# A change to a kernel

A Trainium2 kernel in Tile for eight cores. Each change is traced through the code before it is run; then its result is given, and at the end why.

## The inputs

From the reference program:

~~~python
D_MODEL = 1024
BATCH = 1
SEQ = 1024
DEPTH = 1
N_META = 16
D_MIX = D_MODEL
EPS = 1e-6
DIFF_HEADS = 4
DIFF_QK_DIM = 64
DIFF_V_DIM = 2 * DIFF_QK_DIM
DIFF_WIDTH = DIFF_HEADS * DIFF_V_DIM
ATTN_BLOCK = 128
REL_BUCKETS = 32
REL_MAX_DIST = 128
HGRN_HEADS = 4
HGRN_EXPAND = 128
HGRN_WIDTH = D_MIX - DIFF_WIDTH
HGRN_HEAD_V = HGRN_WIDTH // HGRN_HEADS
HGRN_KDIM = HGRN_HEADS * HGRN_EXPAND
HGRN_CHUNK = 16
COL_SIZES = [DIFF_HEADS * 2 * DIFF_QK_DIM,
             DIFF_HEADS * 2 * DIFF_QK_DIM,
             DIFF_WIDTH,
             HGRN_KDIM,
             HGRN_KDIM,
             HGRN_WIDTH,
             HGRN_WIDTH]
IN_COLS = sum(COL_SIZES)
SPLITS = [int(s) for s in np.cumsum(COL_SIZES)[:-1]]
D_FF = 2816
CONV_WIDTH = 3
kernel_name = "hymba_diffattn_hgrn2_convffn_layer"
_drawn_inputs = setup_float32
def setup_float32(seed: int = 0) -> dict:
    key = jax.random.key(0)
    ks = jax.random.split(key, 17)
    f32 = jnp.float32
    def nrm(k, shape, s):
        return jax.random.normal(k, shape, f32) * s
    def gain(k, shape):
        return 1.0 + 0.02 * jax.random.normal(k, shape, f32)
    return {
        "x": nrm(ks[0], (BATCH, SEQ, D_MODEL), 1.0),
        "meta_tokens": nrm(ks[1], (N_META, D_MODEL), 1.0),
        "rel_bias_table": nrm(ks[2], (REL_BUCKETS, DIFF_HEADS), 0.5),
        "hgrn_lb_logits": nrm(ks[3], (DEPTH + 1, HGRN_KDIM), 0.1),
        "ln_mix_pre": gain(ks[4], (DEPTH, D_MODEL)),
        "ln_mix_post": gain(ks[5], (DEPTH, D_MODEL)),
        "w_in": nrm(ks[6], (DEPTH, D_MODEL, IN_COLS), D_MODEL ** -0.5),
        "diff_lambda": nrm(ks[7], (DEPTH, 4, DIFF_QK_DIM), 0.1),
        "diff_subln": gain(ks[8], (DEPTH, DIFF_V_DIM)),
        "hgrn_gnorm": gain(ks[9], (DEPTH, HGRN_HEAD_V)),
        "w_out": nrm(ks[10], (DEPTH, D_MIX, D_MODEL), D_MIX ** -0.5),
        "ln_ffn_pre": gain(ks[11], (DEPTH, D_MODEL)),
        "ln_ffn_post": gain(ks[12], (DEPTH, D_MODEL)),
        "w_ffn_up": nrm(ks[13], (DEPTH, D_MODEL, 2 * D_FF), D_MODEL ** -0.5),
        "ffn_conv_w": nrm(ks[14], (DEPTH, CONV_WIDTH, 2 * D_FF), CONV_WIDTH ** -0.5),
        "ffn_conv_b": nrm(ks[15], (DEPTH, 2 * D_FF), 0.01),
        "w_ffn_down": nrm(ks[16], (DEPTH, D_FF, D_MODEL), D_FF ** -0.5),
    }
def setup_float32(seed=0):
    import zlib
    import numpy as np
    out = dict(_drawn_inputs(seed))
    spreads = {}
    factors = {'ln_mix_post': 3.299,
     'diff_subln': 4.154,
     'hgrn_gnorm': 5.17,
     'ln_ffn_pre': 3.39,
     'ln_ffn_post': 4.999,
     'ffn_conv_b': 6.939}
    for name, (base, spread) in spreads.items():
        noise = np.random.default_rng([zlib.crc32(name.encode()), seed]).standard_normal(out[name].shape)
        drawn = base * np.exp(spread * noise) if base else spread * noise
        out[name] = __import__('jax').numpy.asarray(drawn.astype(out[name].dtype))
    for name, factor in factors.items():
        out[name] = (out[name] * factor).astype(out[name].dtype)
    return out
def setup_inputs():
    return {k: jnp.asarray(v).astype(jnp.bfloat16) for k, v in setup_float32(0).items()}
~~~

## The kernel

This version passes the check below. Parts that the changes do not touch are left out, as marked.

~~~python
import math
import ml_dtypes
import numpy as np
import concourse.bass as bass
import concourse.tile as tile
from concourse import mybir
from concourse.replica_groups import get_cc_xor_peer_info
BF = mybir.dt.bfloat16
F32 = mybir.dt.float32
I16 = mybir.dt.int16
A = mybir.AluOpType
AF = mybir.ActivationFunctionType
AX = mybir.AxisListType
D = 1024
KT = 8
NM = 16
SEQ = 1024
L = NM + SEQ
FF = 2816
FS = 384
EPS = 1e-6
LAM_INIT = 0.2
CL = 40.0
GROUPS = [list(range(8))]
ORDER = """
hank wl pk:0 pl z1:0 z1:1 lower_bound2 z1a:0 z1a:1 lam2 rbo z2p:0 z2p:1 pq eka:0 z2:0 z3:0 z3a:0 z2:1 z2k:0 zqm z3:1 z3a:1 zq z2k:1 pi mg z4k:0 z4q:0 z3d rc z4k:1 kb:0 kb:1 z4q:1 ei em wl2 pk:1 ro qd ekm pg k2 ekb:1 z0 ekb:0 eka:1 eg k1 ekb:1 rm:7:1 k3 rm:6:0 k1 rm:5:1 pt0 pv:0 rm:7:1 rm:4:0 xoc rm:6:0 rm:5:1 eg sg pv:1 rm:4:0 rm:7:0 mm pv:2 rm:7:0 rm:5:0 rm:6:1 mm rm:4:1 rm:5:0 pv:3 mh rm:6:1 rm:0:0 rm:4:1 rm:1:0 pt0 mr:1 sg z0 pu mh mr:1 rm:0:0 ev sc:0 mr:1 rm:1:0 vtt qb chain:0 vtt mq chain:1 mq rm:3:0 rm:3:0 ms:1 sc:1 sp:1:0 rm:2:0 chain:2 sc:2 sp:1:3 vx ms:1 chain:3 sp:1:5 rm:2:0 pvs:1 sp:1:0 sg sp:1:2 sc:3 sp:1:1 sp:1:3 se sp:1:5 sp:1:2 mr:0 sp:1:1 k4 mr:0 hb mr:0 po sp:1:6 sp:1:4 ms:0 sp:1:6 wsc:0 hb o1 sp:0:1 sp:0:2 sp:1:4 wsc:1 vx o1 sp:0:0 pvm:1:0 ms:0 sp:0:3 sp:0:1 o1 sp:0:0 sp:0:2 pvm:1:1 pvs:0 o2 pvm:0:0 sp:0:3 pvm:0:1 pvm:0:2 pvm:0:3 o2 o2v sp:1:7 on:0:0 on:0:1 pvm:1:2 pvm:1:3 pvm:1:4 pvm:1:5 pvm:1:6 ot:0:1 o3 on:0:0 ot:0:0 sp:1:7 pvm:1:7 wm:1 ot:0:1 on:1:0 ot:0:0 ht on:1:0 ot:1:0 ht on:1:1 ot:1:0 ot:1:1 sa:0 ot:1:1 sa:1 wm:2 wh:0
"""
def input_shard_spec():
    return {}
def _consts():
    ident = np.eye(128, dtype=np.float32).astype(ml_dtypes.bfloat16)
    anti = np.eye(128, dtype=np.float32)[::-1].copy().astype(ml_dtypes.bfloat16)
    d = np.arange(384) - 127
    n = np.maximum(d, 0)
    nf = np.maximum(n, 1).astype(np.float32)
    large = 16 + (np.log(nf / np.float32(16)) / np.float32(math.log(8)) * np.float32(16)).astype(np.int32)
    bucket = np.where(n < 16, n, np.minimum(large, 31))
    oneh = np.zeros((33, 384), np.float32)
    for x in range(384):
        if d[x] < 0:
            oneh[32, x] = -1e30
        else:
            oneh[bucket[x], x] += 1.0
            oneh[31, x] -= 1.0
    oneh = oneh.astype(ml_dtypes.bfloat16)
    leaf = np.triu(np.ones((128, 128), np.int16))
    core = np.zeros((8, 128, 4), np.float32)
    for c in range(8):
        core[c, :, 0] = float(c % 2 == 0)
        core[c, :, 1] = float(c % 2 == 1)
        core[c, :, 2] = float(c < 4)
        core[c, :, 3] = float(c >= 4)
    return ident, anti, oneh, leaf, core
def kernel(tc, ins, outs):
    nc = tc.nc
    V, S, P, T = nc.vector, nc.scalar, nc.gpsimd, nc.tensor
    ident_np, anti_np, oneh_np, leaf_np, core_np = _consts()
    c_ident = nc.inline_tensor(ident_np, name="c_ident")
    c_anti = nc.inline_tensor(anti_np, name="c_anti")
    c_oneh = nc.inline_tensor(oneh_np, name="c_oneh")
    c_leaf = nc.inline_tensor(leaf_np, name="c_leaf")
    c_core = nc.inline_tensor(core_np, name="c_core")
    ET = mybir.EngineType
    pid = nc.partition_id([ET.PE, ET.DVE, ET.Pool])
    head = pid // 2
    par = pid % 2
    fs0 = pid * 256 + pid * 3 // 4 * 128
    fsr = [2 * r + r * 3 // 4 for r in range(8)]
    own = par * 512 + NM
    oth = par * -512 + (NM + 512)
    x2 = ins["x"][0]
    w_in = ins["w_in"][0].rearrange("(k p) c -> p k c", p=128)
    wo_src = ins["w_out"][0].rearrange("(k p) c -> p k c", p=128)
    wu_src = ins["w_ffn_up"][0].rearrange("(k p) c -> p k c", p=128)
    wd_in = ins["w_ffn_down"][0]
    out2 = outs[0][0]
    with (
        tc.sbuf_pool(name="sb", bufs=1) as sb,
        tc.psum_pool(name="psb", bufs=1) as psb,
        tc.tile_pool(name="dr", bufs=1, space=bass.MemoryType.DRAM) as dr,
        tc.manual_schedule(),
    ):
        free = [1]
        def bank_free(*b):
            free[:0] = b
        def bank_take(*b):
            for i in b:
                free.remove(i)
        def bk(i, name):
            return psb.tile([128, 512], F32, name=name, tag=f"b{i}")
        def bkh(i, name):
            return psb.tile([128, 1024], BF, name=name, tag=f"b{i}")
        def nxt():
            b = free.pop(0)
            free.append(b)
            return b
        def ab(name):
            return bk(nxt(), name)
        def abh(name):
            return bkh(nxt(), name)
        def st(shape, dt, name):
            return pool[-1].tile(shape, dt, name=name)
        pool = [sb]
        rS = st([128, 8, 128], BF, "rS")
        rH = st([128, 8, 66], BF, "rH")
        rA = [st([128, 8, n], BF, f"rA{n}") for n in (66, 64)]
        KP = ((0, 1, 0), (1, 1, 0), (2, 2, 0), (4, 4, 0), (0, 4, 1), (4, 4, 1))
        KX = {(c, k0 + k): (i, k) for i, (k0, n, c) in enumerate(KP) for k in range(n)}
        rX = [st([128, 8, n, 64], BF, f"rX{i}") for i, (_, n, _) in enumerate(KP)]
        rG = [[st([128, 8, 64], BF, f"rG{j}{c}") for c in range(2)] for j in range(3)]
        rO = [st([128, 8, 512], BF, f"rO{j}") for j in range(2)]
        rR = st([128, 8, 128], BF, "rR")
        va_x = st([128, 8, 129], BF, "va_x")
        shared = [va_x[:], rR[:], rS[:], rH[:], *[r[:] for r in rA], *[r[:] for r in rX], *[r[:] for q in rG for r in q], *[r[:] for r in rO]]
        ident = st([128, 128], BF, "ident")
        anti = st([128, 128], BF, "anti")
        oneh = st([33, 384], BF, "oneh")
        leaf = st([128, 128], I16, "leaf")
        core = st([128, 4], F32, "core")
        vec1 = st([8, 128], BF, "vec1")
        vec2 = st([4, 128], BF, "vec2")
        vec = st([48, 128], BF, "vec")
        tabx = st([33, 1], BF, "tabx")
        lamv = st([128, 4, 64], BF, "lamv")
        wo = st([128, KT, D], BF, "wo")
        wu = st([128, KT, 2 * FS], BF, "wu")
        xo = st([128, KT, 130], BF, "xo")
        phase_a = tc.sbuf_pool(name="pa", bufs=1)
        pool.append(phase_a.__enter__())
        xT = st([128, KT, L], BF, "xT")
        wf = st([128, KT, 128], BF, "wf")
        wq = st([128, KT, 128], BF, "wq")
        wi = st([128, KT, 128], BF, "wi")
        wg = st([128, KT, 128], BF, "wg")
        wqk = st([128, KT, 128], BF, "wqk")
        wv = st([128, KT, 128], BF, "wv")
        xm = st([16, D], BF, "xm")
        S.dma_start(out=vec1[:], in_=ins["ln_mix_pre"][0].rearrange("(k p) -> k p", p=128))
        S.dma_start(out=ident[:], in_=c_ident[:, :])
        S.dma_start(out=xm[:], in_=ins["meta_tokens"][:, :])
        S.preload_act_table_set("natural_log_exp_and_others")
        SY = nc.sync
        def ldx(k):
            SY.dma_start(out=xT[:, k, NM:L], in_=x2[:, k * 128:(k + 1) * 128], transpose=True)
        for k in range(KT):
            ldx(k)
        spid = SY.partition_id()
        shead = spid // 2
        sfs0 = spid * 256 + spid * 3 // 4 * 128
        for ks in (slice(4, 8),):
            SY.dma_start(out=wqk[:, ks, 0:64], in_=w_in[:, ks, bass.ds(spid * 64, 64)])
            SY.dma_start(out=wqk[:, ks, 64:128], in_=w_in[:, ks, bass.ds(512 + spid * 64, 64)])
        SY.dma_start(out=wq[:], in_=w_in[:, :, bass.ds(1536 + shead * 128, 128)])
        SY.dma_start(out=wi[:], in_=w_in[:, :, bass.ds(2560 + shead * 128, 128)])
        SY.dma_start(out=wv[:], in_=w_in[:, :, bass.ds(1024 + shead * 128, 128)])
        SY.dma_start(out=wg[:], in_=w_in[:, :, bass.ds(3072 + shead * 128, 128)])
        def ldp(out, src):
            P.dma_start(out=out, in_=src)
        TH = NM + 512
        onesr = st([128, TH], BF, "onesr")
        ones = sb.tile([128, 128], BF, name="ones")
        V.memset(ones[:], 1.0)
        V.memset(onesr[:], 1.0)
        V.memset(tabx[:], 1.0)
        V.memset(vec[:], 0.0)
        ldp(wf[:], w_in[:, :, bass.ds(2048 + head * 128, 128)])
        ldp(oneh[:], c_oneh[:, :])
        ldp(tabx[0:32, :], ins["rel_bias_table"][:, bass.ds(head, 1)])
        ldp(vec2[0:2, :], ins["hgrn_lb_logits"][:, bass.ds(head * 128, 128)])
        ldp(vec2[2:3, :], ins["hgrn_gnorm"][:, :])
        ldp(vec2[3:4, :], ins["diff_subln"][:, :])
        ldp(core[:], c_core[bass.ds(pid, 1), :, :].rearrange("a p c -> (a p) c"))
        ldp(lamv[:].rearrange("p a b -> p (a b)"), ins["diff_lambda"][0].rearrange("a b -> (a b)").partition_broadcast(128))
        onef = st([1, 1], BF, "onef")
        V.memset(onef[:], 1.0)
        epsc = sb.tile([128, 1], F32, name="epsc")
        V.memset(epsc[:], EPS)
        Ab = st([128, 4, 128], BF, "Ab")
        warm = bk(0, "warm")
        for i in range(4):
            T.matmul(warm[:], ones[:], onesr[:, 0:512], start=True, stop=True)
        Am = st([16, 16], BF, "Am")
        stH = st([128, 8, 66], BF, "stH")
        stA = [st([128, 8, n], BF, f"stA{n}") for n in (66, 64)]
        qT = st([128, L], BF, "qT")
        kT = st([128, L], BF, "kT")
        va_m = st([16, 129], BF, "va_m")
        vown = st([128, 4, 129], BF, "vown")
        rn = st([128, 1], F32, "rn")
        rno = st([128, 4], F32, "rno")
        mxp = st([128, 3, 8], F32, "mxp")
        V.memset(Am[:], 0.0)
        V.memset(va_m[:], 1.0)
        V.memset(mxp[:], -3e38)
        V.memset(rn[:], 0.0)
        P.memset(qT[64:128, :], 0.0)
        P.memset(kT[64:128, :], 0.0)
        P.memset(kT[64:65, :], 1.0)
        P.memset(Ab[:], 0.0)
        for q in range(2):
            ldp(wqk[:, 0:4, 64 * q:64 * q + 64], w_in[:, 0:4, bass.ds(512 * q + pid * 64, 64)])
        P.memset(stH[:], 0.0)
        V.memset(vown[:, :, 128:129], 1.0)
        with tc.collective(replica_groups=GROUPS, shared_outs=shared, sems=23) as cc:
            sems = list(cc.sems)
            def send_ag(dst, src, pat="R p f -> S p R f"):
                s = sems.pop()
                cc.remote_dma_broadcast_einops(dst, src, remote_sem=s, repeat=pat)
                cc.wait_inc(s, 16, acquire=[dst])
            def send_aa(dst, src):
                s = sems.pop()
                cc.remote_dma_broadcast_einops(dst, src, remote_sem=s, rearrange="R p S f -> S p R f")
                cc.wait_inc(s, 16, acquire=[dst])
            X = {}
            vt1 = sb.tile([128, 8], F32, name="vt1")
            pv = bkh(4, "pv")
            T.transpose(pv[:, 0:8], vec1[:, :], ident[0:8, 0:8])
            V.tensor_copy(vt1[:], pv[:, 0:8])
            for k in range(KT):
                T.transpose(pv[:, 16 + k * 16:16 + (k + 1) * 16], xm[:, k * 128:(k + 1) * 128], ident[0:16, 0:16])
            V.tensor_copy(xT[:, :, 0:NM], pv[:, 16:144].rearrange("p (k t) -> p k t", t=16))
            vt2 = sb.tile([128, 4], F32, name="vt2")
            lbt = st([128, 4], F32, "lbt")
            lb = lbt[:, 2:3]
            def lower_bound():
                pv2 = X["pv2"]
                V.tensor_copy(vt2[:], pv2[:, 0:4])
                V.tensor_tensor(lbt[:, 0:1], vt2[:, 1:2], vt2[:, 0:1], A.subtract)
                V.tensor_scalar(lbt[:, 0:1], lbt[:, 0:1], CL, -CL, A.min, A.max)
            def lower_bound2():
                S.activation(lbt[:, 1:2], lbt[:, 0:1], AF.Exp)
                S.activation(ls[:, 2:4], ls[:, 0:2], AF.Exp)
                V.tensor_scalar(lbt[:, 1:2], lbt[:, 1:2], 1.0, None, A.add)
                V.reciprocal(lbt[:, 2:3], lbt[:, 1:2])
                V.tensor_tensor(lbt[:, 3:4], lbt[:, 2:3], core[:, 0:1], A.mult)
# ... lines 236 to 238 left out
            def lam():
                lv = lamv[:].rearrange("p (a b) c -> p a b c", b=2)
                V.tensor_tensor(lt[:], lv[:, :, 0, :], lv[:, :, 1, :], A.mult)
                V.tensor_reduce(ls[:, 0:2], lt[:], axis=AX.X, op=A.add)
            def lam2():
                V.tensor_tensor(ls[:, 4:5], ls[:, 3:4], ls[:, 2:3], A.subtract)
                V.tensor_scalar(ls[:, 4:5], ls[:, 4:5], -LAM_INIT, None, A.add)
                V.scalar_tensor_tensor(fm[:], ls[:, 4:5], core[:, 1:2], core[:, 0:1], A.mult, A.add)
# ... lines 247 to 252 left out
            for k in range(KT):
                sq = pool[-1].tile([128, L], BF, name="sq", tag="sq", bufs=4)
# ... lines 255 to 285 left out
                if k < 5 or k == 7:
# ... lines 287 to 289 left out
                    if k == 7:
                        s56 = pool[-1].tile([128, L], BF, name="sq", tag="sq", bufs=4)
# ... lines 292 to 309 left out
            G = st([128, TH], F32, "G")
# ... lines 311 to 313 left out
            EQ = st([128, TH], BF, "EQ")
            EK = st([128, TH], BF, "EK")
# ... lines 316 to 319 left out
            QX = st([128, 16, 4, 32], BF, "QX")
# ... lines 321 to 347 left out
            vt = sb.tile([128, 48], F32, name="vt")
            sub8 = sb.tile([128, 1], F32, name="sub8")
            pt = {}
            def tp():
                return pool[-1].tile([128, 128], F32, name="Tp", tag="Tp", bufs=5)
            def proj_own(dst, w):
                for k in range(KT):
                    T.matmul(dst[:], w[:, k, :], xg[:, k, bass.ds(own, 512)], start=k == 0, stop=k == KT - 1)
            def meta(w, m0):
                for k in range(KT):
                    T.matmul(mb[:, m0:m0 + 16], w[:, k, :], xg[:, k, 0:NM], start=k == 0, stop=k == KT - 1,
                             skip_group_check=True)
            def pl():
                T.matmul(psq[1][:], ones[:], sq7[:, 0:512], start=False, stop=True)
            def mg():
                meta(wqk, 64)
                meta(wg, 48)
                for w, c0 in ((wi, 96), (wv, 224)):
                    for k in range(KT):
                        T.matmul(mb[0:16, c0:c0 + 128], xg[:, k, 0:NM], w[:, k, :], start=k == 0, stop=k == KT - 1,
                                 skip_group_check=True)
                T.matmul(mb[0:16, 80:81], rb[:, 0:16], onef[:], start=True, stop=True, skip_group_check=True)
                for b in range(4):
                    T.matmul(mb[:, 81 + b:82 + b], rb[:, NM + b * 128:NM + (b + 1) * 128], onef[:], start=True, stop=True,
                             skip_group_check=True)
            HS = (slice(0, NM + 256), slice(NM + 256, TH))
            HX = (slice(NM, NM + 256), slice(NM + 256, TH))
            def z1(h):
                a, x = HS[h], HX[h]
                V.tensor_tensor(zf[:, x], pf[:, h * 256:h * 256 + 256], rown[:, x], A.mult)
                if h == 0:
                    V.tensor_tensor(zf[:, 0:NM], mb[:, 16:32], rown[:, 0:NM], A.mult)
                V.tensor_scalar(zf[:, a], zf[:, a], -CL, None, A.max)
            def z1a(h):
                a, x = HS[h], HX[h]
                S.activation(ef[:, a], zf[:, a], AF.Exp, scale=-1.0)
                S.activation(l1[:, x], ef[:, x], AF.Ln, bias=1.0)
                S.activation(lf[:, x], ef[:, x], AF.Ln, bias=1.0, scale=lb)
                if h == 0:
                    S.activation(l1[:, 0:NM], ef[:, 0:NM], AF.Ln, bias=1.0, scale=core[:, 0:1])
                    S.activation(lf[:, 0:NM], ef[:, 0:NM], AF.Ln, bias=1.0, scale=lbt[:, 3:4])
            def z2(h):
                a = HS[h]
                V.tensor_tensor_scan(G[:, a], lf[:, a], l1[:, a], 0.0 if h == 0 else G[:, NM + 255:NM + 256], A.add, A.subtract)
            def z2p(h):
                a = HS[h]
                P.tensor_tensor(kk[:, a], lf[:, a], l1[:, a], A.subtract)
            def z2k(h):
                a = HS[h]
                S.activation(kk[:, a], kk[:, a], AF.Exp)
                S.activation(kk[:, a], kk[:, a], AF.Identity, bias=-1.0)
            def z3(h):
                a, x = HS[h], HX[h]
                V.tensor_tensor(Dl[:, x].rearrange("p (c t) -> p c t", t=32), Gc[:, 8 * h:8 * h + 8, :],
                                Gc[:, 8 * h:8 * h + 8, 15:16].to_broadcast([128, 8, 32]), A.subtract)
                if h == 0:
                    V.tensor_scalar(Dl[:, 0:NM], G[:, 0:NM], G[:, 7:8], None, A.subtract)
            def z3a(h):
                a = HS[h]
                S.activation(EK[:, a], Dl[:, a], AF.Exp, scale=-1.0)
                S.activation(EQ[:, a], Dl[:, a], AF.Exp)
            def hank():
                pbk = X["pbk"]
                vrow = st([1, 384], BF, "vrow")
                V.tensor_copy(vrow[:], pbk[0:1, 0:384])
                vdr = dr.tile([1, 384], BF, name="vdr")
                P.dma_start(out=vdr[:], in_=vrow[:])
                va_ = vdr[:]
                SY.dma_start(out=hk[:], in_=bass.AP(tensor=va_.tensor, offset=va_.offset, ap=[[1, 128], [1, 256]]))
            def wl():
                for k in range(0, KT, 2):
                    k_ = (k + 4) % 8
# ... lines 420 to 429 left out
            Gm = Gc[:, :, 15]
            def z3d():
                Gb = Gc[:, :, 15].rearrange("p (b j) -> p b j", j=4)
                V.tensor_tensor(P5[:, 0, :].rearrange("p (b j) -> p b j", j=4), Gb[:, :, 3:4].to_broadcast([128, 4, 4]), Gb, A.subtract)
                V.tensor_scalar(P5[:, 1, 0:4], Gm[:, 0:4], G[:, 7:8], None, A.subtract)
                V.tensor_tensor(P5[:, 1, 4:16].rearrange("p (b j) -> p b j", j=4), Gb[:, 1:4, :],
                                Gb[:, 0:3, 3:4].to_broadcast([128, 3, 4]), A.subtract)
                V.tensor_tensor(dend[:], G[:, TH - 1:TH], Gm[:, 15:16], A.subtract)
                for d in range(1, 4):
                    P.tensor_tensor(P5[:, 1 + d, d:16], Gm[:, d:16], Gm[:, 0:16 - d], A.subtract)
                S.activation(P5[:, 0:2, :], P5[:, 0:2, :], AF.Exp)
                S.activation(dend[:], dend[:], AF.Exp)
                S.activation(P5[:, 2:5, :], P5[:, 2:5, :], AF.Exp)
            def kb(h):
                cs = slice(8 * h, 8 * h + 8)
                V.tensor_tensor(klB[:, h * 256:h * 256 + 256].rearrange("p (c t) -> p c t", t=32),
                                kl[:, NM + h * 256:NM + h * 256 + 256].rearrange("p (c t) -> p c t", t=32),
                                P5[:, 0, cs].unsqueeze(2).to_broadcast([128, 8, 32]), A.mult)
            def qd():
                for d in range(1, 4):
                    f = P5[:, 1 + d, :].rearrange("p (b j) -> p b j", j=4)[:, :, d:4].unsqueeze(3).to_broadcast([128, 4, 4 - d, 32])
                    P.tensor_tensor(QXb[:, :, 0:4 - d, d, :], QXb[:, :, d:4, 0, :], f, A.mult)
            def qb():
                P.tensor_tensor(qB[:].rearrange("p (c t) -> p c t", t=32), QX[:, :, 0, :],
                                P5[:, 1, :].unsqueeze(2).to_broadcast([128, 16, 32]), A.mult)
            def ro():
                S.activation(roth[:], psq[1][:], AF.Ln, bias=epsc[:], scale=1.0 / D)
                S.activation(roth[:], roth[:], AF.Exp, scale=-0.5)
            def rbo():
                P.tensor_copy(rb[:, 0:TH], rown[0:1, :])
            def pq():
                X["pq"] = bk(4, "pq")
                proj_own(X["pq"], wq)
                meta(wq, 32)
            def zq():
                sc = -(128.0 ** -0.5)
                V.scalar_tensor_tensor(qh[:, NM:TH], X["pq"][:], sc, rown[:, NM:TH], A.mult, A.mult)
            def zqm():
                V.scalar_tensor_tensor(qh[:, 0:NM], mb[:, 32:48], -(128.0 ** -0.5), rown[:, 0:NM], A.mult, A.mult)
            def z4k(h):
                a = HS[h]
                V.scalar_tensor_tensor(kl[:, a], EK[:, a], 1e30, kk[:, a], A.min, A.mult)
            def z4q(h):
                x = HX[h]
                V.scalar_tensor_tensor(QX[:, 8 * h:8 * h + 8, 0, :], EQ[:, x].rearrange("p (c t) -> p c t", t=32), 1e30,
                                       qh[:, x].rearrange("p (c t) -> p c t", t=32), A.min, A.mult)
                if h == 0:
                    V.scalar_tensor_tensor(qlm[:], EQ[:, 0:NM], 1e30, qh[:, 0:NM], A.min, A.mult)
            def z0():
                S.activation(E0[:], G[:, NM:TH], AF.Exp)
                yield
                P.tensor_tensor(q0[:], qh[:, NM:TH], E0[:], A.mult)
            def pi():
                X["pi"] = bk(6, "pi")
                for b in range(4):
                    for k in range(KT):
                        T.matmul(X["pi"][:, b * 128:(b + 1) * 128], xg[:, k, bass.ds(par * 512 + (NM + b * 128), 128)],
                                 wi[:, k, :], start=k == 0, stop=k == KT - 1)
            def em():
                S.activation(va_m[:, 0:128], mb[0:16, 224:352], AF.Copy, scale=rn[0:16, 0:1])
                S.copy(zg[:, 0:NM], mb[:, 48:64])
            def wl2():
                for h_ in range(2):
                    SY.dma_start(out=wu[:, :, h_ * FS:(h_ + 1) * FS], in_=wu_src[:, :, bass.ds(sfs0 + h_ * FF, FS)])
            def ei():
                S.activation(vm[:], mb[0:16, 96:224], AF.Copy, scale=rn[0:16, 0:1])
                for b in range(4):
                    S.activation(vh[:, b, :], X["pi"][:, b * 128:(b + 1) * 128], AF.Copy, scale=rno[:, b:b + 1])
            def pg():
                X["pg"] = bk(7, "pg")
                proj_own(X["pg"], wg)
            def eg():
                S.copy(zg[:, NM:TH], X["pg"][:])
                bank_free(7)
                yield
                P.tensor_tensor(zg[:], zg[:], rown[:], A.mult)
            def sg():
                V.tensor_scalar(zc[:], zg[:], -CL, None, A.max)
                yield
                S.activation(zc[:], zc[:], AF.Exp, scale=-1.0)
                S.activation(zc[:], zc[:], AF.Ln, bias=1.0)
                S.activation(zc[:], zc[:], AF.Exp, scale=-1.0)
                yield
                P.tensor_tensor(zg[:], zg[:], zc[:], A.mult)
            def k1():
                pk = bkh(3, "pk")
                for b in range(4):
                    T.transpose(pk[:, b * 128:(b + 1) * 128], klB[:, b * 128:(b + 1) * 128], ident[:])
                T.transpose(pk[0:16, 512:640], kl[:, 0:NM], ident[:])
                yield
                V.tensor_copy(klT[:], pk[:, 0:512].rearrange("p (b c) -> p b c", c=128))
                V.tensor_copy(klm[:], pk[0:16, 512:640])
            def k2():
                pa = X["pa"] = bk(4, "pa")
                T.matmul(pa[:], zer[:], xg[:, 0, 0:512], start=True, stop=False, skip_group_check=True)
                for c in range(16):
                    b, j = c // 4, c % 4
                    T.matmul(pa[j * 32:(j + 1) * 32, c * 32:(b + 1) * 128], kl[:, NM + c * 32:NM + c * 32 + 32],
                             QX[:, c, 0:4 - j, :].rearrange("p d t -> p (d t)"), start=False, stop=c == 15, skip_group_check=True)
            def k3():
                V.copy_predicated(Ab[:], leaf[:].unsqueeze(1).to_broadcast([128, 4, 128]),
                                  X["pa"][:].rearrange("p (b t) -> p b t", t=128))
                bank_free(4)
            def k4():
                V.copy_predicated(Am[:], leaf[0:16, 0:16], X["pam"][0:16, 128:144])
            def pt0():
                X["pam"] = bk(6, "pam")
                T.matmul(X["pam"][0:16, 128:144], kl[:, 0:NM], qlm[:], start=True, stop=True)
                T.matmul(X["pam"][:, 256:384], klm[:], vm[:], start=True, stop=True)
                yield
                X["Tp", 0] = tp()
                V.tensor_copy(X["Tp", 0][:], X["pam"][:, 256:384])
            def pu():
                X["pu"] = bk(5, "pu")
                for b in range(4):
                    T.matmul(X["pu"][:, b * 128:(b + 1) * 128], klT[:, b, :], vh[:, b, :], start=True, stop=True)
            def chain(b):
                Tn = X["Tp", b + 1] = tp()
                V.scalar_tensor_tensor(Tn[:], X["Tp", b][:], P5[:, 1, 4 * b + 3:4 * b + 4], X["pu"][:, b * 128:(b + 1) * 128], A.mult, A.add)
            def sc(b):
                S.copy(Sc[:, b, :], X["Tp", b][:])
            def se():
                V.tensor_scalar(Se[:], X["Tp", 4][:], dend[:], None, A.mult)
                send_ag(rS[:], Se[:])
            def po():
                po, pom = X["po"], X["pom"] = bk(5, "po"), bk(6, "pom")
                T.matmul(pom[:, 0:16], vm[:], Am[:], start=True, stop=True)
                for b in range(4):
                    T.matmul(po[:, b * 128:(b + 1) * 128], vh[:, b, :], Ab[:, b, :], start=b == 0, stop=False, skip_group_check=True)
                    T.matmul(po[:, b * 128:(b + 1) * 128], Sc[:, b, :], qB[:, b * 128:(b + 1) * 128],
                             start=False, stop=False, skip_group_check=True)
            def o1():
                po, pom = X["po"], X["pom"]
                V.tensor_scalar(S0[:], rS[:, bass.ds(head * 2, 1), :].rearrange("p a c -> p (a c)"), core[:, 1:2], None, A.mult)
                yield
                T.matmul(po[:], S0[:], q0[:], start=False, stop=True, skip_group_check=True)
                yield
                S.activation(osq[:, 0:NM], pom[:, 0:NM], AF.Square)
                S.activation(osq[:, NM:TH], po[:], AF.Square)
            def o2():
                pom = X["pom"]
                pn = ab("pn")
                T.matmul(pom[:, 16:32], ones[:], osq[:, 0:NM], start=True, stop=True)
                T.matmul(pn[:], ones[:], osq[:, NM:TH], start=True, stop=True)
                yield
                S.activation(rh[:, 0:NM], pom[:, 16:32], AF.Ln, bias=epsc[:], scale=1.0 / 128)
                S.activation(rh[:, NM:TH], pn[:], AF.Ln, bias=epsc[:], scale=1.0 / 128)
                S.activation(rh[:], rh[:], AF.Exp, scale=-0.5)
            def o2v():
                gn = vt2[:, 2:3]
                V.scalar_tensor_tensor(zg[:, 14:16], X["pom"][:, 14:16], gn, zg[:, 14:16], A.mult, A.mult)
                V.scalar_tensor_tensor(zg[:, NM:TH], X["po"][:], gn, zg[:, NM:TH], A.mult, A.mult)
            def o3():
                V.tensor_tensor(stH[:, :, 0:2], zg[:, 14:16].unsqueeze(1).to_broadcast([128, 8, 2]),
                                rh[:, 14:16].unsqueeze(1).to_broadcast([128, 8, 2]), A.mult)
                V.tensor_tensor(stH[:, :, bass.ds(par * -2 + 2, 64)], zg[:, NM:TH].rearrange("p (b t) -> p b t", t=64),
                                rh[:, NM:TH].rearrange("p (b t) -> p b t", t=64), A.mult)
                send_aa(rH[:], stH[:])
            def xc(b):
                return slice(NM + b * 128, NM + (b + 1) * 128)
            def pk(i):
                X["pqk", i] = bk(i, "pqk")
                for k in range(KT):
                    T.matmul(X["pqk", i][:], wqk[:, k, :], xg[:, k, bass.ds((own, oth)[i], 512)],
                             start=k == 0, stop=k == KT - 1)
            def rc():
                V.tensor_copy(rno[:], mb[:, 81:85])
                V.tensor_copy(rn[0:16, 0:1], mb[0:16, 80:81])
            def eka(i):
                r_ = rown[:, NM:TH] if i == 0 else roth[:]
                V.scalar_tensor_tensor(qT[0:64, bass.ds((own, oth)[i], 512)], X["pqk", i][0:64, :], 0.125, r_[0:64, :], A.mult, A.mult)
            def ekb(i):
                r_ = rown[:, NM:TH] if i == 0 else roth[:]
                if i:
                    S.copy(tk[64:128, 0:512], X["pqk", i][64:128, :])
                    yield
                    P.tensor_tensor(kT[0:64, bass.ds(oth, 512)], tk[64:128, 0:512], r_[64:128, :], A.mult)
                    return
                V.tensor_tensor(kT[0:64, bass.ds((own, oth)[i], 512)], X["pqk", i][64:128, :], r_[64:128, :], A.mult)
            def ekm():
                V.scalar_tensor_tensor(qT[0:64, 0:NM], mb[0:64, 64:80], 0.125, rown[0:64, 0:NM], A.mult, A.mult)
                V.tensor_tensor(kT[0:64, 0:NM], mb[64:128, 64:80], rown[64:128, 0:NM], A.mult)
            def pv(b4):
                if b4 == 0:
                    X["pvx"] = bk(0, "pvx")
                for k in range(KT):
                    T.matmul(X["pvx"][:, b4 * 128:(b4 + 1) * 128], xg[:, k, bass.ds(par * 512 + (NM + b4 * 128), 128)], wv[:, k, :],
                             start=k == 0, stop=k == KT - 1)
            def ev():
                for b in range(4):
                    S.activation(vown[:, b, 0:128], X["pvx"][:, b * 128:(b + 1) * 128], AF.Copy, scale=rno[:, b:b + 1])
                bank_free(0)
            def vx():
                sem = sems.pop()
                V.tensor_copy(va_x[:, bass.ds(par * 4, 4), :], vown[:])
                yield
                for arm in tc.SwitchCoreId([mybir.EngineType.Pool], n=128):
                    c4 = 4 * (arm.logical % 2)
                    peer = get_cc_xor_peer_info(arm.logical, 1, node_id_4=arm.node_id_4)
                    frm = get_cc_xor_peer_info(arm.logical ^ 1, 1, node_id_4=arm.node_id_4)
                    cc.remote_dma(va_x[:, c4:c4 + 4, :], vown[:], remote_sem=sem, pid=peer.peer_pid,
                                  routing_id=peer.peer_routing_id, dma_engine_mask=peer.peer_dma_mask)
                    cc.wait_inc(sem, bin(frm.peer_dma_mask).count("1"), acquire=[va_x[:, 4 - c4:8 - c4, :]])
            def mm():
                psm = ab("psm")
                for j in range(8):
                    T.matmul(psm[:, j * 16:(j + 1) * 16], qT[:, xc(j)], kT[:, 0:NM], start=True, stop=j > 0)
                    if j == 0:
                        T.matmul(psm[:, 0:16], hk[:, 128:256], anti[:, 112:128], start=False, stop=True)
                T.matmul(psm[0:2, 256:272], qT[:, 14:16], kT[:, 0:NM], start=True, stop=False)
                T.matmul(psm[0:2, 256:272], hk[:, 14:16], anti[:, 0:16], start=False, stop=True)
                yield
                V.tensor_reduce(mxp[:, 2, :], psm[:, 0:128].rearrange("p (j t) -> p j t", t=16), axis=AX.X, op=A.max)
                V.tensor_reduce(mxh[:], psm[0:2, 256:272], axis=AX.X, op=A.max)
                V.tensor_scalar(negh[:], mxh[:], -1.0, None, A.mult)
            def rm(j, pc):
                n = min(4, j + 1 - pc * 4) * 128
                sn = ab("sn")
                T.matmul(sn[:, 0:n], qT[:, xc(j)], kT[:, NM + pc * 512:NM + pc * 512 + n], start=True, stop=False, skip_group_check=True)
                if pc == j // 4:
                    o = (j % 4) * 128
                    T.matmul(sn[:, o:o + 128], hk[:, 0:128], anti[:], start=False, stop=j % 4 == 0, skip_group_check=True)
                if j > 0 and pc == (j - 1) // 4:
                    o = ((j - 1) % 4) * 128
                    T.matmul(sn[:, o:o + 128], hk[:, 128:256], anti[:], start=False, stop=True, skip_group_check=True)
                yield
                V.tensor_reduce(mxp[:, pc, j:j + 1], sn[:, 0:n], axis=AX.X, op=A.max)
            def mr(hf):
                hs = slice(hf * 4, hf * 4 + 4)
                V.tensor_tensor(mxp[:, 0, hs], mxp[:, 0, hs], mxp[:, 2, hs], A.max)
                if hf:
                    V.tensor_tensor(mxp[:, 0, hs], mxp[:, 0, hs], mxp[:, 1, hs], A.max)
                V.tensor_scalar(negm[:, hs], mxp[:, 0, hs], -1.0, None, A.mult)
                yield
                pmr = ab("pmr")
                for j4 in range(4):
                    T.matmul(pmr[0:1, j4 * 128:(j4 + 1) * 128], negm[:, hf * 4 + j4:hf * 4 + j4 + 1], ident[:], start=True, stop=True)
                yield
                S.copy(qT[64:65, NM + hf * 512:NM + (hf + 1) * 512], pmr[0:1, :])
            def mh():
                pmh = ab("pmh")
                T.matmul(pmh[0:1, 0:2], negh[:], ident[0:2, 0:2], start=True, stop=True)
                yield
                S.copy(qT[64:65, 14:16], pmh[0:1, 0:2])
            def scores(hf, kb, dst):
                jb = max(kb, 4 * hf)
                n = (4 * hf + 4 - jb) * 128
                T.matmul(dst[:, 0:n], kT[:, xc(kb)], qT[:, NM + jb * 128:NM + jb * 128 + n], start=True, stop=False, skip_group_check=True)
                if kb >= 4 * hf:
                    T.matmul(dst[:, 0:128], anti[:], hk[:, 0:128], start=False, stop=False, skip_group_check=True)
                if jb <= kb + 1 < 4 * hf + 4:
                    o = (kb + 1 - jb) * 128
                    T.matmul(dst[:, o:o + 128], anti[:], hk[:, 128:256], start=False, stop=True, skip_group_check=True)
                yield
                p_ = st([128, n], BF, f"pt{hf}_{kb}")
                S.activation(p_[:], dst[:, 0:n], AF.Exp)
                pt[hf, kb] = (p_, jb)
            def ms(hf):
                q0c = NM + hf * 512
                pst = ab("pst")
                T.matmul(pst[0:16, 0:512], kT[:, 0:NM], qT[:, q0c:q0c + 512], start=True, stop=hf == 1, skip_group_check=True)
                if hf == 0:
                    T.matmul(pst[0:16, 0:128], anti[:, 112:128], hk[:, 128:256], start=False, stop=True, skip_group_check=True)
                yield
                S.activation(ptm[:, 2 + hf * 512:2 + (hf + 1) * 512], pst[0:16, 0:512], AF.Exp)
            def mq():
                pst = ab("pst")
                T.matmul(pst[0:16, 0:2], kT[:, 0:NM], qT[:, 14:16], start=True, stop=False)
                T.matmul(pst[0:16, 0:2], anti[:, 0:16], hk[:, 14:16], start=False, stop=True)
                yield
                S.activation(ptm[:, 0:2], pst[0:16, 0:2], AF.Exp)
            def sp(hf, kb):
                return scores(hf, kb, ab("st_"))
            def pvs(hf):
                if hf == 0:
                    bank_take(0, 4)
                for g in range(2):
                    X["ob", hf, g] = bk(((0, 4), (2, 3))[hf][g], "ob")
                for j in range(4 * hf, 4 * hf + 4):
                    o = X["ob", hf, (j // 2) % 2][:, (j % 2) * 129:(j % 2) * 129 + 129]
                    T.matmul(o, ptm[:, 2 + j * 128:2 + (j + 1) * 128], va_m[:], start=j % 2 == 0, stop=False, skip_group_check=True)
            def pvm(hf, kb):
                for j in range(max(kb, 4 * hf), 4 * hf + 4):
                    o = X["ob", hf, (j // 2) % 2][:, (j % 2) * 129:(j % 2) * 129 + 129]
                    p_, jb = pt[hf, kb]
                    T.matmul(o, p_[:, (j - jb) * 128:(j - jb + 1) * 128], va_x[:, kb, :], start=False, stop=kb == j,
                             skip_group_check=True)
            def on(hf, g):
                obv = X["ob", hf, g][:, 0:258].rearrange("p (b c) -> p b c", c=129)
                j0 = 4 * hf + 2 * g
# ... lines 720 to 727 left out
                if hf == 0:
                    bank_free((0, 4)[g])
            def ot(hf, g):
                ptr = abh("ptr")
                for j2 in range(2):
                    T.transpose(ptr[:, j2 * 128:(j2 + 1) * 128], oT[:, 4 * hf + 2 * g + j2, :], ident[:])
                yield
                dst = stA[hf][:, 4 * g:4 * g + 4, (2, 0)[hf]:(66, 64)[hf]]
                src = ptr[:, 0:256].rearrange("p (b t) -> p b t", t=64)
                if g == 0:
                    S.activation(dst, src, AF.Copy, scale=fm[:])
                else:
                    V.tensor_scalar(dst, src, fm[:], None, A.mult)
            def hb():
                obh = ab("obh")
                T.matmul(obh[0:2, 0:129], ptm[:, 0:2], va_m[:], start=True, stop=True)
                yield
                V.reciprocal(li[0:2, 8:9], obh[0:2, 128:129])
                V.tensor_scalar(ohh[:], obh[0:2, 0:128], li[0:2, 8:9], None, A.mult)
            def ht():
                ptr = abh("ptr")
                T.transpose(ptr[:, 0:2], ohh[:], ident[0:2, 0:2])
                yield
                V.tensor_scalar(stA[0][:, :, 0:2], ptr[:, 0:2].unsqueeze(1).to_broadcast([128, 8, 2]), fm[:], None, A.mult)
            def sa(h):
                send_aa(rA[h][:], stA[h][:])
            def vtt():
                pvb = abh("pvb")
                T.transpose(pvb[:, 0:48], vec[:, :], ident[0:48, 0:48])
                yield
                V.tensor_copy(vt[:], pvb[:, 0:48])
                V.tensor_scalar(sub8[:], vt2[:, 3:4], 1.0 - LAM_INIT, None, A.mult)
            def wsc(h):
                for k in range(4 * h, 4 * h + 4):
                    V.tensor_scalar(wu[:, k, :], wu[:, k, :], vt[:, 8 + k:9 + k], None, A.mult)
            def wm(n):
                w_ = ab("wm")
                for _ in range(n):
                    T.matmul(w_[:], ones[:], wo[:, 4, 0:512], start=True, stop=True)
            def xoc():
                P.tensor_copy(xo[:, :, 0:2], xT[:, :, NM - 2:NM])
                for c in range(2):
                    P.tensor_copy(xo[:, :, 2 + 64 * c:66 + 64 * c], xT[:, :, bass.ds(pid * 64 + (NM + 512 * c), 64)])
            rHf = rH[:].rearrange("p a t -> p (a t)")
            def pmx_sl(i):
                return X["pmx"][i // 3][:, (i % 3) * 130:(i % 3) * 130 + 130]
            def wh(h):
                if h == 0:
                    bank_take(4)
                    X["pmx"] = [bk(2 + i, "pmx") for i in range(3)]
                for i in range(8):
                    T.matmul(pmx_sl(i), wo[:, 4 + h, i * 128:(i + 1) * 128],
                             rHf[:, 132 * h:132 * h + 130],
                             start=h == 0 and i % 3 == 0, stop=False, skip_group_check=True)
# ... lines 782 to 795 left out
            def load_wd(j, lo=0, hi=8):
                for r in rs_[j]:
                    if not lo <= r < hi:
                        continue
                    q = (fsr[r] + j) * 128
                    SY.dma_start(out=wd[j][:, r, :], in_=wd_in[q:q + 128, :])
# ... lines 802 to 812 left out
            CS = (slice(0, 66), slice(66, 130))
            CN = (66, 64)
# ... lines 815 to 817 left out
            def wm2(n):
                for _ in range(n):
                    T.matmul(warm[:], ones[:], wo[:, 4, 0:512], start=True, stop=True)
            def mt(t):
                j, up = t // 2, t % 2
                return up * FS + j * 128, 128
            def hln(k):
                for t in range(6):
                    o = mt(t)[0]
                    T.matmul(phl[:, 2 * t:2 * t + 2], wu[:, k, o:o + 128], h2[0][:, k, 0:2],
                             start=k == 0 and t == 0, stop=k == 7, skip_group_check=True)
            def d_od(h):
                cs = CS[h]
                V.tensor_tensor(od[:, :, cs], rAe[h][:, :, 0, :], rAe[h][:, :, 1, :], A.add)
                V.tensor_tensor(ods[h][:], od[:, :, cs], od[:, :, cs], A.mult)
            def d_pd(h):
                pd = ab("pd")
                T.matmul(pd[:, 0:4 * CN[h]], ones[:], ods[h][:], start=True, stop=True)
                S.activation(rd[h][:], pd[:, 0:4 * CN[h]].rearrange("p (a t) -> p a t", t=CN[h]), AF.Ln,
                             bias=epsc[:], scale=1.0 / 128)
                S.activation(rd[h][:], rd[h][:], AF.Exp, scale=-0.5)
            def d_mx(h):
                for q in range(0, 4, 2):
                    qs = slice(q, q + 2)
                    V.scalar_tensor_tensor(mx[h][:, qs, :], od[:, qs, CS[h]], sub8[:], rd[h][:, qs, :], A.mult, A.mult)
            def d_pm(h, g):
                n = 3 if g < 2 else 2
                for i in range(3 * g, 3 * g + n):
                    for q in range(4):
                        T.matmul(pmx_sl(i)[:, CS[h]], wo[:, q, i * 128:(i + 1) * 128], mx[h][:, q, :], start=False, stop=q == 3,
                                 skip_group_check=True)
            def pmv(h, g):
                n = 3 if g < 2 else 2
                return pmx[g][:, 0:n * 130].rearrange("p (a t) -> p a t", t=130)[:, :, CS[h]], slice(3 * g, 3 * g + n), n
            def d_sq(h, g):
                v, ns, n = pmv(h, g)
                S.activation(msq[h][:, ns, :], v, AF.Square)
            def d_tmp(h, g):
                v, ns, n = pmv(h, g)
                V.tensor_tensor(tmp[h][:, ns, :], v, vt[:, 3 * g:3 * g + n].unsqueeze(2).to_broadcast([128, n, CN[h]]), A.mult)
            def colnorm(src, name, dt, pn_, first=True):
                n, w = src.shape[1], src.shape[2]
                for i in range(n):
                    T.matmul(pn_, ones[:], src[:, i, :], start=first and i == 0, stop=i == n - 1, skip_group_check=not first)
                r_ = st([128, w], F32, name + "r")
                S.activation(r_[:], pn_, AF.Ln, bias=epsc[:], scale=1.0 / D)
                ro = st([128, w], dt, name + "o")
                S.activation(ro[:], r_[:], AF.Exp, scale=-0.5)
                return ro
            def d_h2(h, r1, parts):
                k0 = 0
                for n in parts:
                    gs = slice(k0, k0 + n)
                    V.tensor_tensor(tmp[h][:, gs, :], tmp[h][:, gs, :], r1[:].unsqueeze(1).to_broadcast([128, n, CN[h]]), A.mult)
                    V.tensor_tensor(h2[h][:, gs, :], tmp[h][:, gs, :], xo[:, gs, CS[h]], A.add)
                    for i, (q, m, c) in enumerate(KP):
                        if c == h and k0 < q + m <= k0 + n:
                            send_ag(rX[i][:], h2[h][:, q:q + m, (2, 0)[h]:(66, 64)[h]], "R p k f -> S p R k f")
                    k0 += n
# ... lines 877 to 880 left out
            d_od(1)
            wh(1)
            wh(2)
            d_pd(1)
            wh(3)
            d_mx(0)
            d_mx(1)
# ... lines 888 to 917 left out
            def mid():
                hln(6)
                hln(7)
                n2 = bk(4, "n2")
                r2 = colnorm(hs[:, 0:1, :], "n2", BF, n2[:, 0:130])
                for t in range(6):
                    V.tensor_tensor(uu[t][:, 0:2], phl[:, 2 * t:2 * t + 2], r2[:, 0:2], A.mult)
                send_ag(rR[:], r2[:, 2:130])
                S.preload_act_table_set("gelu_apprx_tanh_and_others")
                for j in range(3):
                    V.tensor_copy(wd[j][0:1, 3 if j == 0 else 1, 0:1], r2[0:1, 0:1])
                    load_wd(j, 3 if j == 0 else 0)
            def conv_cols(t):
                j, up = t // 2, t % 2
                b0 = 16 + 12 * up + j
                return [vt[:, b0 + 3 * i:b0 + 3 * i + 1] for i in range(3)], vt[:, b0 + 9:b0 + 10]
            def rhs(k, c):
                i, q = KX[c, k]
                return rX[i][:, :, q, :]
# ... lines 937 to 943 left out
            def up_mm(ts, c):
                for t in ts:
                    pus[t, c] = bk(ubank[t], "pu")
                for k in range(KT):
                    for t in ts:
                        o, n = mt(t)
                        T.matmul(pus[t, c][0:n, :], wu[:, k, o:o + n], rhs(k, c), start=k == 0, stop=k == KT - 1)
                    if c == 0 and ts[0] == 0 and k == 2:
                        mid()
            def up_a(t, c):
                j, up = t // 2, t % 2
                o, n = mt(t)
                tap, b_ = conv_cols(t)
                pu = pus[t, c]
                b0 = 2 + c * 512
                us = uu[t][0:n, b0:b0 + 512].rearrange("p (r f) -> p r f", f=64)
                rr = rR[0:n, :, 64 * c:64 + 64 * c]
                if c == 1 and t > 3:
                    V.tensor_tensor(us, pu[0:n, :].rearrange("p (r f) -> p r f", f=64), rr, A.mult)
                else:
                    S.activation(uu[t][0:n, b0:b0 + 512], pu[0:n, :], AF.Copy)
                    P.tensor_tensor(us, us, rr, A.mult)
            def up_b(t, c):
                j, up = t // 2, t % 2
                o, n = mt(t)
                tap, b_ = conv_cols(t)
                u = uu[t]
                b0 = 2 + c * 512
                ac = pool[-1].tile([128, 512], F32, name="ac", tag="ac", bufs=3)
                S.activation(ac[0:n, :], u[0:n, b0:b0 + 512], AF.Identity, bias=b_, scale=tap[2])
                cv = pus[t, c, 0] = pool[-1].tile([128, 512], BF, name="cv", tag="cv", bufs=3)
                V.scalar_tensor_tensor(ac[0:n, :], u[0:n, b0 - 1:b0 + 511], tap[1], ac[0:n, :], A.mult, A.add)
                V.scalar_tensor_tensor(cv[0:n, :], u[0:n, b0 - 2:b0 + 510], tap[0], ac[0:n, :], A.mult, A.add)
            def up_c(t, c):
                j = t // 2
                if t % 2:
                    V.tensor_tensor(stG[j][c][:].rearrange("p a t -> p (a t)"), pus[t, c, 0][:, :],
                                    gel[j][:, c * 512:(c + 1) * 512], A.mult)
            def up_d(t, c):
                j = t // 2
                if t % 2:
                    send_aa(rG[j][c][:], stG[j][c][:])
                else:
                    S.activation(gel[j][:, c * 512:(c + 1) * 512], pus[t, c, 0][:, :], AF.Gelu_apprx_tanh)
            groups = [([0, 1, 2, 3], 0), ([4, 5], 0)] + [([t], 1) for t in range(6)]
            late = []
            def advance(nxt_):
                late.insert(0, nxt_)
                if nxt_:
                    up_a(*nxt_)
                if len(late) > 2 and late[2]:
                    up_c(*late[2])
                if len(late) > 1 and late[1]:
                    up_b(*late[1])
                if len(late) > 2 and late[2]:
                    up_d(*late[2])
# ... lines 1000 to 1017 left out
            PB = (((0, 4), (4, 4)), ((0, 4), (4, 3), (7, 1)))
            def pyi(c, i):
                return max(q for q in range(len(PB[c])) if PB[c][q][0] <= i)
# ... lines 1021 to 1035 left out
            def squares(c, *qs):
                for q in qs:
                    i0, n = PB[c][q]
                    is_ = slice(i0, i0 + n)
                    y = py[c][q][:, 0:64 * n].rearrange("p (i t) -> p i t", t=64)
                    S.activation(ysq[c][:, is_, :], y, AF.Square)
                    V.tensor_tensor(yg[c][:, is_, :], y, vt[:, 40 + i0:40 + i0 + n].unsqueeze(2).to_broadcast([128, n, 64]), A.mult)
            ysb = {}
            def ysm_(c, *qs):
                if c not in ysb:
                    ysb[c] = bk(3, "ys")
                pr = slice(64 * c, 64 * c + 64)
                for q in qs:
                    T.matmul(ysb[c][pr, 0:1], ysq[c][:, q, :], ones[:, 0:1], start=q == 0, stop=q == 7)
# ... lines 1050 to 1094 left out
~~~

## The check

Each version is built for the chip and then run in the instruction-level simulator with its race detector on. The run must end, and the outputs must be finite and agree with the reference within bounds. A version can fail by a data race, a semaphore race, a deadlock, NaN or inf, wrong values, a read of memory that it has not written, or a refusal by the build. The simulator fills memory that was never written with NaN and refuses most reads of bytes that still belong to an earlier tile. Tile gives a tile its slot at its first write; tiles of one tag take their slots in the order in which the code first writes them, while other ready work may be reordered; a deadlock over slots is found when the kernel is built.

## Change 1, to the kernel above

~~~diff
--- before.py
+++ after.py
@@ -23,7 +23,7 @@
 CL = 40.0
 GROUPS = [list(range(8))]
 ORDER = """
-hank wl pk:0 pl z1:0 z1:1 lower_bound2 z1a:0 z1a:1 lam2 rbo z2p:0 z2p:1 pq eka:0 z2:0 z3:0 z3a:0 z2:1 z2k:0 zqm z3:1 z3a:1 zq z2k:1 pi mg z4k:0 z4q:0 z3d rc z4k:1 kb:0 kb:1 z4q:1 ei em wl2 pk:1 ro qd ekm pg k2 ekb:1 z0 ekb:0 eka:1 eg k1 ekb:1 rm:7:1 k3 rm:6:0 k1 rm:5:1 pt0 pv:0 rm:7:1 rm:4:0 xoc rm:6:0 rm:5:1 eg sg pv:1 rm:4:0 rm:7:0 mm pv:2 rm:7:0 rm:5:0 rm:6:1 mm rm:4:1 rm:5:0 pv:3 mh rm:6:1 rm:0:0 rm:4:1 rm:1:0 pt0 mr:1 sg z0 pu mh mr:1 rm:0:0 ev sc:0 mr:1 rm:1:0 vtt qb chain:0 vtt mq chain:1 mq rm:3:0 rm:3:0 ms:1 sc:1 sp:1:0 rm:2:0 chain:2 sc:2 sp:1:3 vx ms:1 chain:3 sp:1:5 rm:2:0 pvs:1 sp:1:0 sg sp:1:2 sc:3 sp:1:1 sp:1:3 se sp:1:5 sp:1:2 mr:0 sp:1:1 k4 mr:0 hb mr:0 po sp:1:6 sp:1:4 ms:0 sp:1:6 wsc:0 hb o1 sp:0:1 sp:0:2 sp:1:4 wsc:1 vx o1 sp:0:0 pvm:1:0 ms:0 sp:0:3 sp:0:1 o1 sp:0:0 sp:0:2 pvm:1:1 pvs:0 o2 pvm:0:0 sp:0:3 pvm:0:1 pvm:0:2 pvm:0:3 o2 o2v sp:1:7 on:0:0 on:0:1 pvm:1:2 pvm:1:3 pvm:1:4 pvm:1:5 pvm:1:6 ot:0:1 o3 on:0:0 ot:0:0 sp:1:7 pvm:1:7 wm:1 ot:0:1 on:1:0 ot:0:0 ht on:1:0 ot:1:0 ht on:1:1 ot:1:0 ot:1:1 sa:0 ot:1:1 sa:1 wm:2 wh:0
+hank wl pk:0 pl z1:0 z1:1 lower_bound2 z1a:0 z1a:1 lam2 rbo z2p:0 z2p:1 pq eka:0 z2:0 z3:0 z3a:0 z2:1 z2k:0 zqm z3:1 z3a:1 zq z2k:1 pi mg z4k:0 z4q:0 z3d rc z4k:1 kb:0 kb:1 z4q:1 ei em wl2 pk:1 ro qd ekm pg k2 ekb:1 z0 ekb:0 eka:1 eg k1 ekb:1 rm:7:1 k3 rm:6:0 k1 rm:5:1 pt0 pv:0 rm:7:1 rm:4:0 xoc rm:6:0 rm:5:1 eg sg pv:1 rm:4:0 rm:7:0 mm pv:2 rm:7:0 rm:5:0 rm:6:1 mm rm:4:1 rm:5:0 pv:3 mh rm:6:1 rm:0:0 rm:4:1 rm:1:0 mr:1 pt0 sg z0 pu mh mr:1 rm:0:0 ev sc:0 mr:1 rm:1:0 vtt qb chain:0 vtt mq chain:1 mq rm:3:0 rm:3:0 ms:1 sc:1 sp:1:0 rm:2:0 sp:1:3 chain:2 sc:2 vx ms:1 chain:3 sp:1:5 rm:2:0 pvs:1 sp:1:0 sc:3 sg sp:1:2 sp:1:1 sp:1:3 se sp:1:5 sp:1:2 mr:0 sp:1:1 k4 mr:0 hb mr:0 po sp:1:6 sp:1:4 ms:0 sp:1:6 wsc:0 hb sp:0:2 o1 sp:0:1 sp:1:4 wsc:1 vx o1 sp:0:0 pvm:1:0 ms:0 sp:0:3 sp:0:1 o1 sp:0:0 sp:0:2 o2 pvm:1:1 pvs:0 pvm:0:0 sp:0:3 pvm:0:1 o2v o2 pvm:0:2 pvm:0:3 sp:1:7 on:0:0 pvm:1:2 on:0:1 pvm:1:3 pvm:1:4 pvm:1:5 pvm:1:6 ot:0:1 ht ot:0:0 o3 on:0:0 sp:1:7 pvm:1:7 wm:1 ot:0:1 on:1:0 ot:0:0 on:1:0 ot:1:0 ht on:1:1 ot:1:0 ot:1:1 sa:0 ot:1:1 sa:1 wm:2 wh:0
 """
 def input_shard_spec():
     return {}
~~~

### Trace

1. The diff has one hunk, inside `ORDER`; no function body changes.
 - `mr:1` (first) moves before the second `pt0`.
 - `sp:1:3` moves before `chain:2`; `sc:3` moves before `sg`.
 - `sp:0:2` moves before `o1` and `sp:0:1`.
 - `o2` (first) moves before `pvm:1:1 pvs:0`; `o2v` moves before the second `o2`.
 - `on:0:1` moves behind `pvm:1:2`.
 - The first `ht` and first `ot:0:0` move ahead of `o3` and the second `on:0:0`.
 Touched: rotating banks from `free`, `zg`, `rh`, `oT`, `stA`.

2. Do the small moves keep their data? The first part of `mr:1` reads columns 4 to 7 of `mxp`, whose `rm` reductions are done. `sc:3` reads `X["Tp", 4]`... corrected: `sc(b)` reads `X["Tp", b]`, so `sc:3` reads Tp 3, made by `chain:2`. It still follows `chain:2`, and `chain:3` reads the same tile. Closed.

3. Does `o2v` before the second `o2` lose anything? `o2v` uses `pom[:, 14:16]`, `po` and `gn`; the second `o2` reads `pom[:, 16:32]` and `pn` and writes `rh`. Neither reads the other's result, and `o3`, which needs both, is later. Closed.

4. Banks: `nxt` does `free.pop(0)` then `free.append(b)`, so a bank can be handed out while its previous tile still has a reader to come. Start is `free = [1]`; `eg` gives [7,1]. `rm:7:1` takes 7; `k3` adds 4 in front. Then rm:6:0 4, rm:5:1 1, rm:4:0 7, rm:7:0 4, mm 1, rm:5:0 7, rm:6:1 4, rm:4:1 1, mh 7, rm:0:0 4, rm:1:0 1, mr:1 7. `ev` frees 0: [0,4,1,7]. vtt 0, mq 4, rm:3:0 1, ms:1 7, sp:1:0 0, rm:2:0 4, sp:1:3 1, sp:1:5 7, sp:1:2 0, sp:1:1 4, mr:0 1, hb 7, sp:1:6 0, sp:1:4 4, ms:0 1. Each earlier user's second part has been issued by then. List: [7,0,4,1].

5. New middle: sp:0:2 7, sp:0:1 0, sp:0:0 4, sp:0:3 1, then `o2` (pn) 7 after the second `sp:0:2`. The list is [0,4,1,7]; `pvs:0` runs `bank_take(0, 4)`, leaving [1,7]. Banks 0 and 4 held sp:0:1 and sp:0:0, both already exponentiated. This part holds.

6. Tail: `sp:1:7` takes bank 1, giving [7,1]. Its second part, `S.activation(p_[:], dst[:, 0:n], AF.Exp)`, is far later. `on:0:0` runs its first part. `on:0:1` ends in `bank_free((0, 4)[g])` with g=1: [4,7,1]. `ot:0:1` takes 4, `ht` takes 7, and `ot:0:0` takes 1. In the old order the second `on:0:0` freed bank 0 before `ot:0:0`, which then took 0. Now `ot:0:0` takes bank 1 while `sp:1:7`'s scores still await their reader.

7. Does tag `b1` with one slot survive this? The new `ptr` gets its slot at the first `T.transpose`, which needs the release of `st_`, which depends on all its accessors, including the Exp issued two tokens later. By itself the PE could wait for that Exp if nothing on ScalarE before the Exp needs this transpose.

8. What stands between? The second `on:0:0` does, and `ot:0:0` transposes `oT[:, 0]` and `oT[:, 1]`, the blocks that `on:0:0` produces. Lines 720 to 727 of `on` are left out, so the engine of the write and its place around the yield are not printed. The closing `bank_free` comes in the second part, so the reading of `ob` appears to last until then, which puts the `oT` write there as well. Then the transpose is traced before the write: it reads blocks never written, and the later write must wait for the transpose (write after read).

9. If that write is on ScalarE, the circle closes: transpose waits for the Exp on bank 1; the Exp stands behind `on:0:0`'s write; that write waits for the transpose. The kernel is traced inside `tc.manual_schedule()`, which keeps each engine's instructions in the order written, so the Exp cannot pass. A builder placing slots in code order sticks as well, because the slot is wanted before the old tile's last reader is issued. If the write were on VectorE and the Exp could go first, the outcome would be a read of unwritten `oT`.

10. Remaining: `ht` holds bank 7 until its second part. `on:0:0` frees 0, so the list becomes [0,4,7,1]; `wm:1` takes 0 and `ot:1:0` takes 4, after `ot:0:1`'s second part. No further clash.

11. Forecast: the printed rotation gives bank 1 to `ot:0:0` ahead of the last reader of `sp:1:7`, a slot wait which the build meets before any data is read. A deadlock is ranked first, and the unwritten `oT` read second.

Verdict before the run: it deadlocks (chance of passing: 5 in 100).

### Result

The version deadlocked.

~~~text
concourse.bass_interp.DeadlockException: Deadlock detected!
Tile ptr_1196 (needed by I-1197, InstMatmult from kernel.py::733) is waiting for a slot of tag 'b1' of pool 'psb' (bufs=1); all of that tag's slots are held by st__1167.
If the tiles on a line above must be live at the same time, raise bufs= for their tag or give some of them another tag.
Core 0, ins I-1198, InstMatmult from kernel.py::733 deadlocked waiting for instruction I-1197, InstMatmult from kernel.py::733 to start in instruction I-1198
Core 0, ins I-1203, InstActivation from kernel.py::724 deadlocked waiting for instruction I-1197, InstMatmult from kernel.py::733 to complete in instruction I-1203
Core 0, ins I-1204, InstActivation from kernel.py::724 deadlocked waiting for instruction I-1198, InstMatmult from kernel.py::733 to complete in instruction I-1204
Core 0, ins I-1204, InstActivation from kernel.py::724 deadlocked waiting for instruction I-1203, InstActivation from kernel.py::724 to start in instruction I-1204
Core 0, ins I-1206, InstActivation from kernel.py::685 deadlocked waiting for instruction I-1204, InstActivation from kernel.py::724 to start in instruction I-1206
Core 0, ins I-1207, InstMatmult from kernel.py::715 deadlocked waiting for instruction I-1206, InstActivation from kernel.py::685 to complete in instruction I-1207
Core 0, ins I-1207, InstMatmult from kernel.py::715 deadlocked waiting for instruction I-1198, InstMatmult from kernel.py::733 to start in instruction I-1207
Core 0, ins I-1209, InstMatmult from kernel.py::766 deadlocked waiting for instruction I-1207, InstMatmult from kernel.py::715 to start in instruction I-1209
Core 0, ins I-1212, InstActivation from kernel.py::738 deadlocked waiting for instruction I-1198, InstMatmult from kernel.py::733 to complete in instruction I-1212
Core 0, ins I-1212, InstActivation from kernel.py::738 deadlocked waiting for instruction I-
~~~

## Trying a fix

Steps 6 to 9 found it: `ptr_1196` is the first `ot:0:0`'s tile, `st__1167` `sp:1:7`'s; I-1203 and I-1204 are likely `on:0:0`'s left-out `oT` writes, I-1206 the Exp. The message is cut. `ot:0:0` must follow the second `on:0:0`; `ht` behind it restores the later rotation.

~~~diff
--- before.py
+++ after.py
@@ -24,5 +24,5 @@
 GROUPS = [list(range(8))]
 ORDER = """
-hank wl pk:0 pl z1:0 z1:1 lower_bound2 z1a:0 z1a:1 lam2 rbo z2p:0 z2p:1 pq eka:0 z2:0 z3:0 z3a:0 z2:1 z2k:0 zqm z3:1 z3a:1 zq z2k:1 pi mg z4k:0 z4q:0 z3d rc z4k:1 kb:0 kb:1 z4q:1 ei em wl2 pk:1 ro qd ekm pg k2 ekb:1 z0 ekb:0 eka:1 eg k1 ekb:1 rm:7:1 k3 rm:6:0 k1 rm:5:1 pt0 pv:0 rm:7:1 rm:4:0 xoc rm:6:0 rm:5:1 eg sg pv:1 rm:4:0 rm:7:0 mm pv:2 rm:7:0 rm:5:0 rm:6:1 mm rm:4:1 rm:5:0 pv:3 mh rm:6:1 rm:0:0 rm:4:1 rm:1:0 mr:1 pt0 sg z0 pu mh mr:1 rm:0:0 ev sc:0 mr:1 rm:1:0 vtt qb chain:0 vtt mq chain:1 mq rm:3:0 rm:3:0 ms:1 sc:1 sp:1:0 rm:2:0 sp:1:3 chain:2 sc:2 vx ms:1 chain:3 sp:1:5 rm:2:0 pvs:1 sp:1:0 sc:3 sg sp:1:2 sp:1:1 sp:1:3 se sp:1:5 sp:1:2 mr:0 sp:1:1 k4 mr:0 hb mr:0 po sp:1:6 sp:1:4 ms:0 sp:1:6 wsc:0 hb sp:0:2 o1 sp:0:1 sp:1:4 wsc:1 vx o1 sp:0:0 pvm:1:0 ms:0 sp:0:3 sp:0:1 o1 sp:0:0 sp:0:2 o2 pvm:1:1 pvs:0 pvm:0:0 sp:0:3 pvm:0:1 o2v o2 pvm:0:2 pvm:0:3 sp:1:7 on:0:0 pvm:1:2 on:0:1 pvm:1:3 pvm:1:4 pvm:1:5 pvm:1:6 ot:0:1 ht ot:0:0 o3 on:0:0 sp:1:7 pvm:1:7 wm:1 ot:0:1 on:1:0 ot:0:0 on:1:0 ot:1:0 ht on:1:1 ot:1:0 ot:1:1 sa:0 ot:1:1 sa:1 wm:2 wh:0
+hank wl pk:0 pl z1:0 z1:1 lower_bound2 z1a:0 z1a:1 lam2 rbo z2p:0 z2p:1 pq eka:0 z2:0 z3:0 z3a:0 z2:1 z2k:0 zqm z3:1 z3a:1 zq z2k:1 pi mg z4k:0 z4q:0 z3d rc z4k:1 kb:0 kb:1 z4q:1 ei em wl2 pk:1 ro qd ekm pg k2 ekb:1 z0 ekb:0 eka:1 eg k1 ekb:1 rm:7:1 k3 rm:6:0 k1 rm:5:1 pt0 pv:0 rm:7:1 rm:4:0 xoc rm:6:0 rm:5:1 eg sg pv:1 rm:4:0 rm:7:0 mm pv:2 rm:7:0 rm:5:0 rm:6:1 mm rm:4:1 rm:5:0 pv:3 mh rm:6:1 rm:0:0 rm:4:1 rm:1:0 mr:1 pt0 sg z0 pu mh mr:1 rm:0:0 ev sc:0 mr:1 rm:1:0 vtt qb chain:0 vtt mq chain:1 mq rm:3:0 rm:3:0 ms:1 sc:1 sp:1:0 rm:2:0 sp:1:3 chain:2 sc:2 vx ms:1 chain:3 sp:1:5 rm:2:0 pvs:1 sp:1:0 sc:3 sg sp:1:2 sp:1:1 sp:1:3 se sp:1:5 sp:1:2 mr:0 sp:1:1 k4 mr:0 hb mr:0 po sp:1:6 sp:1:4 ms:0 sp:1:6 wsc:0 hb sp:0:2 o1 sp:0:1 sp:1:4 wsc:1 vx o1 sp:0:0 pvm:1:0 ms:0 sp:0:3 sp:0:1 o1 sp:0:0 sp:0:2 o2 pvm:1:1 pvs:0 pvm:0:0 sp:0:3 pvm:0:1 o2v o2 pvm:0:2 pvm:0:3 sp:1:7 on:0:0 pvm:1:2 on:0:1 pvm:1:3 pvm:1:4 pvm:1:5 pvm:1:6 ot:0:1 o3 on:0:0 ot:0:0 ht sp:1:7 pvm:1:7 wm:1 ot:0:1 on:1:0 ot:0:0 on:1:0 ot:1:0 ht on:1:1 ot:1:0 ot:1:1 sa:0 ot:1:1 sa:1 wm:2 wh:0
 """
 def input_shard_spec():
~~~

After the second `on:0:0` the list is [0,7,1,4]: `ot:0:0` takes 0, `ht` 7, `wm:1` 1 after the Exp, `ot:1:0` 4, `ot:1:1` 0 and `wm:2` 7. Each earlier reader is already traced, and `oT` is likely written before its transpose. `wh:0` leaves [1,0,7], as in the original kernel, so the left-out users of `ab` see unchanged banks. The risk left is a fault among the other moves that the deadlock hid; their bank recount shows none. Chance of passing: 91 in 100.

The patched version passed the check.

The pass bears out the circle: the patch removes two of its links at once, the wait for bank 1 and the transpose ahead of the second `on:0:0`, so the run does not tell the two apart. It gives up `ot:0:0`'s early place, and `ht` no longer runs ahead of `o3` and the second `on:0:0`. The `oT` write and the later users of `ab` were guesses at left-out lines. The patched version was not run on a chip.

## Why change 1 failed

Under `tc.manual_schedule()`, which keeps each engine's instructions in the order written, a tile may take a bank early only if neither that bank's last reader nor anything ahead of it on its engine waits, directly or through other work, for the instructions that write the new tile. Before the change, the second `on:0:0` came before `ot:0:0`: it freed bank 0 for `ptr`, and likely wrote `oT` before the transpose.

On a chip. The build stops while the instructions are being ordered, so no program exists and nothing reaches a chip.

The trace in hindsight. The forecast was right. Step 6 decided it, and its rotation recounts exactly; step 9's ScalarE circle is what the message prints.

Step 7 is false in "the Exp issued two tokens later": it is the third token after `ot:0:0`, with `o3` and the second `on:0:0` between. Step 9 goes too far in "sticks as well": a slot wanted before the old tile's last reader is issued does not stop the build by itself, because other ready work may go ahead of the waiting write. Here that reader was not ready, as it stood behind activations that wait for the transposes.

Steps 8 and 9 rested on left-out lines of `on`; the message settles that `on` holds ScalarE activations which wait for the transposes. That they write `oT` remains likely. The order ranked second, transposing `oT` before that write, is gone from the patched version.

To carry over. When tokens of a hand-written order move, rerun the bank rotation and, where a tile takes a bank whose last reader comes later, check whether that reader, or anything ahead of it on its in-order engine, waits directly or through other work for the instructions that write the new tile. Also check that a moved first part still follows the call that writes what it reads and frees the bank it used to take.
